# A change to a kernel

A Trainium2 kernel in raw Bass. Each change is traced through the code before it is run; then its result is given, and at the end why.

## The inputs

From the reference program:

~~~python
D_MODEL = 1024
BATCH = 1
SEQ = 256
DEPTH = 2
HEAD_DIM = 64
NA_HEADS = 8
DIFF_HEADS = 4
GQA_Q_HEADS = 8
GQA_KV_HEADS = 2
BRANCH_WIDTH = 512
N_BRANCHES = 3
D_FF = 2816
GRID_W = 64
NA_WIN_ROWS = 8
NA_WIN_COLS = 16
WINDOW = 128
BLOCK = 128
T5_BUCKETS = 32
T5_MAX_DIST = 128
T5_HEADS = DIFF_HEADS + GQA_Q_HEADS
NEG_INF = -1e30
EPS = 1e-6
PROJ_SPLITS = (
    NA_HEADS * HEAD_DIM, NA_HEADS * HEAD_DIM, NA_HEADS * HEAD_DIM,
    DIFF_HEADS * 2 * HEAD_DIM, DIFF_HEADS * 2 * HEAD_DIM, DIFF_HEADS * 2 * HEAD_DIM,
    GQA_Q_HEADS * HEAD_DIM, GQA_KV_HEADS * HEAD_DIM, GQA_KV_HEADS * HEAD_DIM,
)
W_IN_COLS = sum(PROJ_SPLITS)
PROJ_OFFSETS = tuple(sum(PROJ_SPLITS[:i + 1]) for i in range(len(PROJ_SPLITS) - 1))
CHUNK = 64
N_MEM = 256
N_A_LAYERS = DEPTH // 2
N_B_LAYERS = DEPTH - N_A_LAYERS
MAIN_WIDTH = 3 * D_MODEL // 4
MEM_WIDTH = D_MODEL // 4
MIX_WIDTH = MAIN_WIDTH + MEM_WIDTH
HG_HEAD_DIM = 128
HG_HEADS = MAIN_WIDTH // HG_HEAD_DIM
MEM_HEADS = 4
def setup_inputs(seed=0):
    out = dict(first_inputs(seed))
    for name, value in second_inputs(seed + 1).items():
        if name != "x":
            out[name + "_2"] = value
    return out
def setup_inputs(seed=0):
    import zlib
    import numpy as np
    out = dict(_drawn_inputs(seed))
    spreads = {}
    factors = {'b_gate': 8.0,
     'na_rpb': 3.627,
     'diff_subln_g': 3.693,
     'gqa_sink': 8.0,
     'ffn1_norm_2': 4.724,
     'mix_norm_2': 3.891,
     'mem_norm_2': 8.0,
     'mem_q_gain_2': 8.0,
     'mem_k_gain_2': 8.0,
     'hgrn_o_gain_2': 5.566,
     'fox_q_gain_2': 25.037,
     'kv_norm_2': 8.0,
     'fox_f_bias_2': 5.952,
     'fox_k_gain_2': 21.96,
     'ffn2_norm_2': 5.561}
    for name, (base, spread) in spreads.items():
        noise = np.random.default_rng([zlib.crc32(name.encode()), seed]).standard_normal(out[name].shape)
        drawn = base * np.exp(spread * noise) if base else spread * noise
        out[name] = __import__('jax').numpy.asarray(drawn.astype(out[name].dtype))
    for name, factor in factors.items():
        out[name] = (out[name] * factor).astype(out[name].dtype)
    return out
~~~

## The kernel

This version passes the check below. Parts that the changes do not touch are left out, as marked.

~~~python
import math
from contextlib import ExitStack
import numpy as np
import concourse.bass as bass
from concourse import mybir
F32 = mybir.dt.float32
F32R = mybir.dt.float32r
ALU = mybir.AluOpType
ACT = mybir.ActivationFunctionType
AX_X = mybir.AxisListType.X
P = 128
D_MODEL = 1024
SEQ = 256
DEPTH = 2
D_FF = 2816
KT = D_MODEL // P
FT = D_FF // P
TT = SEQ // P
HD = 64
EPS = 1e-6
SCALE = HD ** -0.5
NEG = -1e30
GRID_W = 64
RING = 4
# ... lines 25 to 27 left out
C_ID, C_BLK, C_PRE, C_ONE, C_NAM, C_SEG, C_LEFT, C_HM, C_CAUS, C_HOT, C_GM, C_END = np.cumsum(
    [0, P, P, P, P, GRID_W, 7 * P, P, 8 * P, TT * SEQ, 512, 512]).tolist()
R_NORM, R_FINAL, R_FFN1, R_MIX, R_MEM, R_KV, R_FFN2 = 0, 48, 56, 72, 88, 104, 112
R_BG, R_LB, R_HG, R_SUB, R_MQ, R_MK, R_FQ, R_FK, R_FB = 0, 48, 54, 55, 57, 59, 61, 62, 63
# ... lines 32 to 74 left out
        self.fill = [0] * 8
        self.o = 0
        self.link = 0
    def use(self, bank):
        self.fill[bank] += 1
        return self.fill[bank]
# ... lines 81 to 89 left out
def mixed_transformer(nc, A, C, out):
    def k_tiles(w):
        return w.rearrange("(k p) n -> p k n", p=P)
    ffn_w = [(A["ffn_w_gate"][l, j], A["ffn_w_up"][l, j], A["ffn_w_down"][l, j])
# ... lines 94 to 111 stand in the diff
                 + [("gqa", 8 + j, 8 * P + (j // 2) * HD) for j in range(4)])
# ... lines 113 to 117 left out
    t5_tab = nc.dram_tensor("t5_tab", [12, 512], F32).ap()
    rpb_tab = nc.dram_tensor("rpb_tab", [DEPTH, 120, P], F32).ap()
    with ExitStack() as ctx:
        def sb(name, shape, dt=F32):
            return ctx.enter_context(nc.sbuf_tensor(name, shape, dt))
        def sem(name):
            return ctx.enter_context(nc.semaphore(name))
# ... lines 125 to 129 left out
        xT = sb("xT", [P, KT, SEQ])
        sq = sb("sq", [P, KT, SEQ])
        h = sb("h", [P, KT, 2 * SEQ], F32R)
        rstd = sb("rstd", [P, SEQ])
        accT = sb("accT", [P, 2, 2, SEQ])
        cst = sb("cst", [P, C_SEG])
        rows = sb("rows", [P, 2, P])
        cols = sb("cols", [P, 2, P])
# ... lines 138 to 160 left out
        K = 1024
# ... lines 162 to 169 left out
        kdup = at("kdup", 24 * K, [P, 2, SEQ])
# ... lines 171 to 174 left out
        biasr = at("biasr", 71 * K, [P, 4, 3 * P])
# ... lines 176 to 186 left out
        hcst = at("hcst", 48 * K, [P, 16 * P])
# ... lines 188 to 199 left out
        fz = at("fz", 80 * K, [P, 4, SEQ])
        fln = at("fln", 84 * K, [P, TT, P])
        fdn = at("fdn", 85 * K, [P, TT, 12])
        caus = at("caus", 85 * K + 256, [P, TT, SEQ])
        ps = ctx.enter_context(nc.psum_tensor("ps", [P, 8, 512], F32))
        ident, blk, pre, one = (cst[:, c:c + P] for c in (C_ID, C_BLK, C_PRE, C_ONE))
        gain = lambda tile, row: cols[:, tile, row:row + 1]
        hcs = lambda c: c - C_SEG
        raw_in = [sem(f"raw_in{i}") for i in range(RING)]
        hi_done, lo_done = sem("hi_done"), sem("lo_done")
# ... lines 210 to 221 stand in the diff
        y_hi, y_lo = sem("y_hi"), sem("y_lo")
        gate_done = sem("gate_done")
        qn_sq, qn_rs, qn_done = sem("qn_sq"), sem("qn_rs"), sem("qn_done")
        f_gate, lf_done = sem("f_gate"), sem("lf_done")
        hx_ready, hs_ready, ho_sq, ho_rs, ho_n, hx_copied = (sem(x) for x in (
            "hx_ready", "hs_ready", "ho_sq", "ho_rs", "ho_n", "hx_copied"))
        bias_in = [sem(f"bias_in{i}") for i in range(4)]
        bias_masked = sem("bias_masked")
        nat_in = [sem("nat_in0"), sem("nat_in1")]
        cst_in, hot_in, vec_in, hcst_in, tab_out = sem("cst_in"), sem("hot_in"), sem("vec_in"), sem("hcst_in"), sem("tab_out")
        zeroed, small_in, small_exp, small_done, nat_turned, t5_done = (sem(x) for x in (
# ... lines 233 to 239 stand in the diff
                (0, R_FINAL, 0, A["final_g"].rearrange("(k p) -> k p", p=P)),
                (0, R_FFN1, 0, A["ffn1_norm_2"].rearrange("l (k p) -> (l k) p", p=P)),
# ... lines 242 to 314 left out
        def _(pool):
# ... lines 316 to 329 left out
            pool.wait_ge(small_in, 16 * DEPTH)
            pool.dma_start(rpb_tab.rearrange("l r c -> r l c"), rpbp[0:120, :, :]).then_inc(tab_out, 16)
# ... lines 332 to 376 stand in the diff
            mm = nc.tensor.matmul
            def fill(b):
# ... lines 379 to 384 stand in the diff
                if not isinstance(e, int) or e >= 2:
                    pe.wait_ge(acc_free, e - 1)
            def product(dst, r, col, rhs, first, last):
                mm(dst, whi[:, r, col:col + P], rhs, start=first, stop=False, skip_group_check=True)
                return mm(dst[:, 0:SEQ], wlo[:, r, col:col + P], rhs[:, 0:SEQ], start=False, stop=last,
                          skip_group_check=True)
# ... lines 391 to 400 stand in the diff
                    elif mid:
                        mid()
            def h_in(k):
# ... lines 404 to 466 left out
            for kind, *arg in PLAN:
                if kind == "load":
# ... lines 469 to 472 left out
                    for j in range(4):
                        for k in (2 * j, 2 * j + 1):
                            for t in range(TT):
                                last = nc.tensor.transpose(ps[:, 4 + j, (k % 2) * SEQ + t * P:(k % 2) * SEQ + (t + 1) * P],
                                                           natl[:, arg[0], t, k * P:(k + 1) * P], ident)
# ... lines 478 to 497 stand in the diff
                    n.g += 2
# ... lines 499 to 531 stand in the diff
                            for kk in range(4):
                                k = 4 * (s % 6) + kk if s < 5 else 4 * (s - 6) + kk
# ... lines 534 to 541 stand in the diff
                    n.x += 4
                elif kind == "mix":
# ... lines 544 to 741 left out
        def _(act_e):
# ... lines 743 to 745 left out
            def split(g, gr):
                if isinstance(g, int) and g >= TOTAL:
                    return
                act_e.wait_ge(raw_in[gr % RING], 4 * g + (16 - 4 * (gr % RING)))
# ... lines 750 to 767 stand in the diff
                    fn(d, src, ACT.Ln, bias=epsc[:, 0:1], scale=1.0 / width).then_inc(drained[b], 1)
                for b in drains:
                    act_e.wait_ge(drained[b], n.fill[b])
                fn(dst, dst, ACT.Exp, scale=-0.5).then_inc(done, 1)
# ... lines 772 to 829 left out
            for kind, *arg in PLAN:
# ... lines 831 to 848 stand in the diff
                elif kind == "mem":
# ... lines 850 to 858 left out
                elif kind == "ffn":
# ... lines 860 to 885 left out
                    n.e += FT
                    n.c += FT
# ... lines 888 to 907 stand in the diff
                    l = arg[0]
                    mid, end = unit_steps(MIX_UNITS, Lmix, PTmix, ymix, lambda k: k)
                    for s in range(27):
# ... lines 911 to 914 left out
                            rows_out(vnat[:, :, v * P:v * P + m], ps[:, 6, 0:TT * m].rearrange("p (t n) -> p t n", t=TT))
# ... lines 916 to 927 stand in the diff
                            end(MIX_STEPS.index(s))
# ... lines 929 to 933 left out
                elif kind == "branch":
                    Lw = Lmix[:, 0].rearrange("p c a n -> p (c a n)")
                    for s in range(6):
# ... lines 937 to 943 left out
                        if s == 2:
# ... lines 945 to 951 stand in the diff
                    n.e += 6
                    n.h += 1
                elif kind == "out":
                    for s in range(4):
# ... lines 956 to 961 stand in the diff
                    n.x += 4
                elif kind == "hgrn":
# ... lines 964 to 1094 left out
        def _(dve):
            n = Place()
            v = nc.vector
            def link(ins):
                n.link += 1
                ins.then_inc(dve_link, 1)
                dve.wait_ge(dve_link, n.link)
            def split(g, gr):
                if isinstance(g, int) and g >= TOTAL:
                    return
                dve.wait_ge(hi_done, g + 1)
                v.tensor_tensor(wlo[:, gr % RING, :], raw[:, gr % RING, :], whi[:, gr % RING, :].bitcast(F32), ALU.subtract)\
# ... lines 1107 to 1115 stand in the diff
                dve.wait_ge(qn_rs, n.q)
                v.scalar_tensor_tensor(dst, dst, g_col, qn[:, :, :], ALU.mult, ALU.mult).then_inc(qn_done, 1)
# ... lines 1118 to 1120 left out
            def unit_steps(units, L, y, ytile, layer=0):
# ... lines 1122 to 1170 left out
                def end(k):
# ... lines 1172 to 1191 left out
                    if 0 <= k - 2 < len(units) and units[k - 2][0] != "diff":
# ... lines 1193 to 1195 left out
                        if units[k - 2][0] == "fox":
                            v.tensor_tensor(yt[:, SEQ:], sq[:, k - 2, :], yt[:, 0:SEQ].bitcast(F32), ALU.subtract).then_inc(y_lo, 1)
                        else:
# ... lines 1199 to 1205 stand in the diff
            link(v.tensor_copy(cols[:, :, :].rearrange("p a n -> p (a n)"), ps[:, 4, 0:SEQ]))
            dve.wait_ge(filled[5], 1)
            v.tensor_tensor(t5s[0:12, :], ps[0:12, 5, :], hot[0:12, 512:1024], ALU.add).then_inc(t5_done, 1)
            lam4 = lamp[:, :, :, :].rearrange("p l (a b) n -> p l a b n", b=2)
            for l in range(DEPTH):
                link(v.tensor_tensor(lam4[:, l, :, 0, :], lam4[:, l, :, 0, :], lam4[:, l, :, 1, :], ALU.mult))
                link(v.tensor_reduce(lamw[:, l, 0:2], lam4[:, l, :, 0, :], AX_X, ALU.add))
# ... lines 1213 to 1218 stand in the diff
            link(v.reciprocal(lbc[:, 2, :], lbc[:, 1, :]))
            link(v.tensor_tensor(lbc[:, 1, :], lbc[:, 1, :], lbc[:, 2, :], ALU.mult))
# ... lines 1221 to 1231 left out
            for kind, *arg in PLAN:
                if kind == "load":
                    for j in range(4):
                        dve.wait_ge(nat_turned, n.x + j + 1)
                        if n.x:
                            dve.wait_ge(h_lo, 4 * n.h)
                        v.tensor_copy(xT[:, 2 * j:2 * j + 2, :].rearrange("p a n -> p (a n)"), ps[:, 4 + j, :]).then_inc(x_ready, 1)
                    n.x += 4
                elif kind == "stats":
# ... lines 1241 to 1260 stand in the diff
                    for k in range(KT):
                        ins = v.scalar_tensor_tensor(xT[:, k, :], xT[:, k, :], gain(0, R_FINAL + k), rstd[:, :], ALU.mult, ALU.mult)
                        if k % 2:
                            ins.then_inc(x_ready, 1)
                    n.x += 4
                elif kind == "mem":
# ... lines 1267 to 1272 left out
                    n.e += 2
# ... lines 1274 to 1285 stand in the diff
                        dve.wait_ge(act_hi, q0 + i + 1)
                        a_t = act[:, bass.ds(2 * i, 2), :]
                        v.tensor_tensor(a_t[:, :, SEQ:], b1, a_t[:, :, 0:SEQ].bitcast(F32), ALU.subtract).then_inc(act_lo, 1)
# ... lines 1289 to 1316 stand in the diff
                    l = arg[0]
                    mid, end = unit_steps(MIX_UNITS, Lmix, ymix, lambda k: k, l)
                    for s in range(27):
# ... lines 1320 to 1334 left out
                        elif s == 14:
# ... lines 1336 to 1338 left out
                            for g_ in range(2):
                                src = slice(HD * g_, HD * g_ + HD)
# ... lines 1341 to 1347 stand in the diff
                            n.post += 1
                            dve.wait_ge(z_post, n.post)
# ... lines 1350 to 1358 left out
                elif kind == "branch":
                    Lw = Lmix[:, 0].rearrange("p c a n -> p (c a n)")
                    d4 = sq[:, 4:8, :].rearrange("p a n -> p (a n)")
                    for s in range(6):
# ... lines 1363 to 1379 left out
                        v.tensor_tensor(gt, ps[:, b:b + 2, :].rearrange("p b (a n) -> p (b a) n", a=2), gt, ALU.mult)\
                            .then_inc(acc_free, 1)
                        if s >= 2:
                            dve.wait_ge(acc_free, n.e + s + 1)
                            g0_ = gates[:, j:j + 4, :]
# ... lines 1385 to 1391 stand in the diff
                    n.g += 6
                    n.e += 6
                    n.h += 1
                elif kind == "out":
                    for s in range(4):
# ... lines 1397 to 1406 stand in the diff
                    n.x += 4
                elif kind == "hgrn":
# ... lines 1409 to 1504 left out
                elif kind == "kv":
                    for s in range(7):
# ... lines 1507 to 1512 left out
                        elif s < 6:
# ... lines 1514 to 1521 stand in the diff
                    n.c += 7
# ... lines 1523 to 1608 left out
~~~

## The check

Each version is built for the chip and then run in the instruction-level simulator with its race detector on. The run must end, and the outputs must be finite and agree with the reference within bounds. A version can fail by a data race, a semaphore race, a deadlock, NaN or inf, wrong values, a read of memory that it has not written, or a refusal by the build. The simulator fills memory that was never written with NaN and refuses most reads of bytes that still belong to an earlier tile.

## Change 1, to the kernel above

~~~diff
--- before.py
+++ after.py
@@ -94,18 +94,19 @@
              for l in range(DEPTH) for j in range(2)]
     ffn_w += [(A[j + "_w_gate_2"][l], A[j + "_w_up_2"][l], A[j + "_w_down_2"][l])
               for l in range(DEPTH) for j in ("ffn1", "ffn2")]
-    PLAN = [("load", 0), ("stats",), ("norm", 0, R_MEM), ("mem", 0), ("norm", 0, R_MEM + KT), ("mem", 1), ("load", 1)]
+    PLAN = [("load", 0), ("stats",), ("norm", R_MEM), ("mem", 0), ("norm", R_MEM + KT), ("mem", 1), ("load", 1)]
     for l in range(DEPTH):
-        PLAN += [("stats",), ("norm", 0, R_NORM + 24 * l), ("ffn", 2 * l),
-                 ("stats",), ("norm", 0, R_NORM + 24 * l + 8), ("mix", l), ("branch", l), ("out", l),
-                 ("stats",), ("norm", 0, R_NORM + 24 * l + 16), ("ffn", 2 * l + 1)]
-    PLAN += [("stats",), ("final",),
-             ("stats",), ("norm", 0, R_FFN1), ("ffn", 4),
-             ("stats",), ("norm", 0, R_MIX), ("hgrn",), ("out", 2),
-             ("stats",), ("norm", 0, R_FFN2), ("ffn", 5),
-             ("stats",), ("norm", 0, R_KV), ("kv",), ("norm", 0, R_FFN1 + KT), ("kvpost",), ("ffn", 6),
-             ("stats",), ("norm", 0, R_MIX + KT), ("fox",), ("out", 3),
-             ("stats",), ("norm", 0, R_FFN2 + KT), ("ffn", 7), ("store",)]
+        g = R_NORM + 24 * l
+        PLAN += [("stats",)] + ([("normed",)] if l else [("norm", g)]) + [("ffn", 2 * l, g + 8)]
+        PLAN += [("stats",), ("normed",), ("mix", l), ("branch", l), ("out", l, g + 16)]
+        PLAN += [("stats",), ("normed",), ("ffn", 2 * l + 1, None if l else g + 24)]
+    PLAN += [("stats", "now"), ("final",),
+             ("stats",), ("norm", R_FFN1), ("ffn", 4, R_MIX),
+             ("stats",), ("normed",), ("hgrn",), ("out", 2, R_FFN2),
+             ("stats",), ("normed",), ("ffn", 5, R_KV),
+             ("stats",), ("normed",), ("kv",), ("norm", R_FFN1 + KT), ("kvpost",), ("ffn", 6, R_MIX + KT),
+             ("stats",), ("normed",), ("fox",), ("out", 3, R_FFN2 + KT),
+             ("stats",), ("normed",), ("ffn", 7, None), ("store",)]
     SLOTS = {"mem": 2, "ffn": FFN_SLOTS, "mix": 27, "branch": 6, "out": 4, "hgrn": 13, "kv": 7, "fox": 7}
     TOTAL = sum(SLOTS.get(p[0], 0) for p in PLAN)
     MIX_UNITS = ([("na", j, j * P) for j in range(4)] + [("diff", 4 + j, (4 + j) * P) for j in range(4)]
@@ -210,12 +211,12 @@
         slot_done = sem("slot_done")
         acc_copied, acc_free = sem("acc_copied"), sem("acc_free")
         z_post = sem("z_post")
-        x_ready, sq_ready = sem("x_ready"), sem("sq_ready")
+        x_ready, summed, pool_link = sem("x_ready"), sem("summed"), sem("pool_link")
         sum_done, rstd_ready = sem("sum_done"), sem("rstd_ready")
-        hf_ready, h_hi, h_lo = sem("hf_ready"), sem("h_hi"), sem("h_lo")
+        merged, h_hi, h_lo = sem("merged"), sem("h_hi"), sem("h_lo")
         silu_done, up_ready, prod_ready = sem("silu_done"), sem("up_ready"), sem("prod_ready")
         act_hi, act_lo = sem("act_hi"), sem("act_lo")
-        down_done, down_copied = sem("down_done"), sem("down_copied")
+        down_done = sem("down_done")
         filled = [sem(f"filled{i}") for i in range(8)]
         drained = [sem(f"drained{i}") for i in range(8)]
         l_ready, p_exp, p_ready = sem("l_ready"), sem("p_exp"), sem("p_ready")
@@ -233,7 +234,7 @@
             "zeroed", "small_in", "small_exp", "small_done", "nat_turned", "t5_done"))
         lb_ready, fz_ready, fz_log, fl_ready = sem("lb_ready"), sem("fz_ready"), sem("fz_log"), sem("fl_ready")
         o_ready = sem("o_ready")
-        act_link, dve_link, pool_link = sem("act_link"), sem("dve_link"), sem("pool_link")
+        act_link, dve_link = sem("act_link"), sem("dve_link")
         out_sem = sem("out_sem")
         block = ctx.enter_context(nc.Block())
         vecs = [(0, R_NORM, 0, A["norm_g"].rearrange("l j (k p) -> (l j k) p", p=P)),
@@ -332,45 +333,62 @@
             pool.wait_ge(t5_done, 1)
             pool.dma_start(t5_tab, t5s[0:12, :]).then_inc(tab_out, 16)
             pool.wait_ge(tab_out, 32)
-            n_bias, n_in, n_masked = 0, [0] * 4, 0
+            n_bias, n_in = 0, [0] * 4
             freed = []
-            for l in range(DEPTH):
-                s = 24 * l
-                for u, (kind, j, _) in enumerate(MIX_UNITS):
-                    for c in range(1 if kind == "diff" else 2):
-                        r = n_bias % 4
-                        if n_bias >= 4:
-                            pool.wait_ge(l_ready, freed[n_bias - 4])
-                        dst = biasr[:, r, :]
-                        if n_bias == 0:
-                            pool.wait_ge(slot_done, 4)
-                        if kind == "na":
-                            for b in range(2):
-                                row = (2 * j + c) * 15 + 4 + b
-                                src = bass.AP(rpb_tab.tensor, (l * 120 + row) * P, [[1, GRID_W], [P, 6], [1, GRID_W]])
-                                pool.dma_start(biasr[b * 64:b * 64 + 64, r, :].rearrange("p (i k) -> p i k", i=6), src)\
-                                    .then_inc(bias_in[r], 16)
-                            n_in[r] += 32
-                            pool.wait_ge(bias_in[r], n_in[r])
-                            tile = dst.rearrange("p (i k) -> p i k", i=6)
-                            mask = cst[:, C_NAM:C_NAM + GRID_W]
-                            nc.gpsimd.tensor_tensor(tile, tile, bass.AP(mask.tensor, mask.offset, [mask.ap[0], [0, 6], [1, GRID_W]]),
-                                                    ALU.add).then_inc(bias_masked, 1)
+            def link(ins):
+                n.link += 1
+                ins.then_inc(pool_link, 1)
+                pool.wait_ge(pool_link, n.link)
+            tt = nc.gpsimd.tensor_tensor
+            for kind, *arg in PLAN:
+                if kind in ("load", "ffn", "out", "final"):
+                    n.x += 4
+                if kind == "stats":
+                    square, total = sq[:, 0:2, :], sq[:, 2:4, :]
+                    for j in range(4):
+                        pool.wait_ge(x_ready, n.x - 3 + j)
+                        x2 = xT[:, 2 * j:2 * j + 2, :]
+                        if j == 0:
+                            link(tt(total, x2, x2, ALU.mult))
                         else:
-                            head = j - 4 if kind == "diff" else 4 + 2 * (j - 8) + c
-                            src = bass.AP(t5_tab.tensor, head * 512, [[1, P], [1, 3 * P]])
-                            pool.dma_start(dst, src).then_inc(bias_in[r], 16)
-                            n_in[r] += 16
-                        n_bias += 1
-                        freed.append(s + 2 * u + (2 if kind == "diff" else c + 1))
-            before, g = {}, 0
-            for kind, *arg in PLAN:
-                before[(kind, *arg)] = g
-                g += SLOTS.get(kind, 0)
-            pool.wait_ge(slot_done, before["ffn", 3])
-            pool.dma_start(hcst[:, :], C[:, C_SEG:C_CAUS]).then_inc(hcst_in, 16)
-            pool.wait_ge(slot_done, before["ffn", 5])
-            pool.dma_start(caus[:, :, :], C[:, C_CAUS:C_HOT].rearrange("p (a n) -> p a n", a=TT)).then_inc(hcst_in, 16)
+                            link(tt(square, x2, x2, ALU.mult))
+                            link(tt(total, total, square, ALU.add))
+                    tt(sq[:, 2, :], sq[:, 2, :], sq[:, 3, :], ALU.add).then_inc(sum_done, 1)
+                elif kind == "mix":
+                    l = arg[0]
+                    s = 24 * l
+                    for u, (what, j, _) in enumerate(MIX_UNITS):
+                        for c in range(1 if what == "diff" else 2):
+                            r = n_bias % 4
+                            if n_bias >= 4:
+                                pool.wait_ge(l_ready, freed[n_bias - 4])
+                            dst = biasr[:, r, :]
+                            if what == "na":
+                                for b in range(2):
+                                    row = (2 * j + c) * 15 + 4 + b
+                                    src = bass.AP(rpb_tab.tensor, (l * 120 + row) * P, [[1, GRID_W], [P, 6], [1, GRID_W]])
+                                    pool.dma_start(biasr[b * 64:b * 64 + 64, r, :].rearrange("p (i k) -> p i k", i=6), src)\
+                                        .then_inc(bias_in[r], 16)
+                                n_in[r] += 32
+                                pool.wait_ge(bias_in[r], n_in[r])
+                                tile = dst.rearrange("p (i k) -> p i k", i=6)
+                                mask = cst[:, C_NAM:C_NAM + GRID_W]
+                                tt(tile, tile, bass.AP(mask.tensor, mask.offset, [mask.ap[0], [0, 6], [1, GRID_W]]), ALU.add)\
+                                    .then_inc(bias_masked, 1)
+                            else:
+                                head = j - 4 if what == "diff" else 4 + 2 * (j - 8) + c
+                                src = bass.AP(t5_tab.tensor, head * 512, [[1, P], [1, 3 * P]])
+                                pool.dma_start(dst, src).then_inc(bias_in[r], 16)
+                                n_in[r] += 16
+                            n_bias += 1
+                            freed.append(s + 2 * u + (2 if what == "diff" else c + 1))
+                elif (kind, *arg[:1]) == ("ffn", 3):
+                    pool.wait_ge(slot_done, n.g)
+                    pool.dma_start(hcst[:, :], C[:, C_SEG:C_CAUS]).then_inc(hcst_in, 16)
+                elif (kind, *arg[:1]) == ("ffn", 5):
+                    pool.wait_ge(slot_done, n.g)
+                    pool.dma_start(caus[:, :, :], C[:, C_CAUS:C_HOT].rearrange("p (a n) -> p a n", a=TT)).then_inc(hcst_in, 16)
+                n.g += SLOTS.get(kind, 0)
         @block.tensor
         def _(pe):
             n = Place()
@@ -379,6 +397,12 @@
                 if n.fill[b]:
                     pe.wait_ge(drained[b], n.fill[b])
                 n.use(b)
+            stats_due = []
+            def statistics():
+                fill(4)
+                n.n += 1
+                pe.wait_ge(sum_done, n.n)
+                mm(ps[:, 4, 0:SEQ], one, sq[:, 2, :], start=True, stop=True).then_inc(filled[4], 1)
             def weights(g):
                 pe.wait_ge(lo_done, g + 1)
             def acc_bank(e):
@@ -391,10 +415,18 @@
             def slot(g, gr, e, er, rhs, nts=(0, 1), mid=None, waits=None):
                 weights(g)
                 acc_bank(e)
+                if waits and len(nts) == 2:
+                    for k in range(KT):
+                        waits(k)
+                        for nt in nts:
+                            last = product(ps[:, 2 * (er % 2) + nt, :], gr % RING, k * SEQ + nt * P, rhs[:, k, :], k == 0, k == KT - 1)
+                    last.then_inc(slot_done, 1)
+                    if stats_due:
+                        stats_due.pop()
+                        statistics()
+                    return
                 for nt in nts:
                     for k in range(KT):
-                        if waits and nt == nts[0]:
-                            waits(k)
                         last = product(ps[:, 2 * (er % 2) + nt, :], gr % RING, k * SEQ + nt * P, rhs[:, k, :], k == 0, k == KT - 1)
                     if nt == nts[-1]:
                         last.then_inc(slot_done, 1)
@@ -478,20 +510,17 @@
                         last.then_inc(nat_turned, 1)
                     n.x += 4
                 elif kind == "stats":
-                    fill(4)
-                    for k in range(KT):
-                        if k % 2 == 0:
-                            pe.wait_ge(sq_ready, 4 * n.n + k // 2 + 1)
-                        last = mm(ps[:, 4, 0:SEQ], one, sq[:, k, :], start=k == 0, stop=k == KT - 1)
-                    last.then_inc(filled[4], 1)
-                    n.n += 1
+                    if arg:
+                        statistics()
+                    else:
+                        stats_due.append(1)
                 elif kind == "final":
                     n.x += 4
-                elif kind == "norm":
+                elif kind in ("norm", "normed"):
                     n.h += 1
                 elif kind == "mem":
                     for s in range(2):
-                        slot(n.g + s, n.g + s, n.e + s, n.e + s, h, waits=h_in)
+                        slot(n.g + s, n.g + s, n.e + s, n.e + s, h, waits=h_in if s == 0 else None)
                     pe.wait_ge(acc_free, n.e + 2)
                     turn_rows(sq[:, 0:2, :], 2)
                     qk_norm()
@@ -499,33 +528,41 @@
                     n.e += 2
                 elif kind == "ffn":
                     for m in range(2):
-                        slot(n.g + m, n.g + m, n.e + m, n.e + m, h, waits=h_in)
+                        slot(n.g + m, n.g + m, n.e + m, n.e + m, h, waits=h_in if m == 0 else None)
                     def pair(i, j):
                         for m in range(2):
                             slot(n.g + 2 + 2 * i + m, n.g + 2 + 2 * j + m, n.e + 2 + 2 * i + m, n.e + m, h)
                     ring_loop(pe, FT // 2 - 1, pair)
                     n.g += FT
                     n.e += FT
-                    for b in range(4, 8):
-                        if n.fill[b]:
-                            pe.wait_ge(drained[b], n.fill[b])
+                    def down(nt):
+                        return ps[:, 2 * ((n.e + nt // 2) % 2) + nt % 2 if nt < 4 else nt, :]
                     for s in range(FT // 2):
                         weights(n.g + s)
                         r = (n.g + s) % RING
-                        if s == 5:
+                        if s == 0:
+                            for m in range(2):
+                                pe.wait_ge(acc_free, n.e - 1 + m)
+                                for k in range(4):
+                                    if m == 0 and k % 2 == 0:
+                                        pe.wait_ge(act_lo, FT // 2 * n.f + k // 2 + 1)
+                                    for nt in (2 * m, 2 * m + 1):
+                                        last = product(down(nt), r, k * 512 + nt * P, act[:, k, :], k == 0, False)
+                        elif s == 5:
                             pe.wait_ge(act_lo, FT // 2 * (n.f + 1))
+                            for b in range(4, 8):
+                                if n.fill[b]:
+                                    pe.wait_ge(drained[b], n.fill[b])
                             for nt in range(KT):
-                                if nt == 4:
-                                    pe.wait_ge(acc_free, n.e)
                                 for kk in range(2):
-                                    last = product(ps[:, (4 + nt) % 8, :], r, kk * D_MODEL + nt * P, act[:, 20 + kk, :],
+                                    last = product(down(nt), r, kk * D_MODEL + nt * P, act[:, 20 + kk, :],
                                                    nt >= 4 and kk == 0, nt < 4 and kk == 1)
                                 if nt in (1, 3):
                                     last.then_inc(down_done, 1)
                         elif s == 10:
                             for nt in range(4):
                                 for kk in range(4):
-                                    last = product(ps[:, nt, :], r, kk * 512 + nt * P, act[:, 16 + kk, :], False, kk == 3)
+                                    last = product(down(4 + nt), r, kk * 512 + nt * P, act[:, 16 + kk, :], False, kk == 3)
                                 if nt == 1:
                                     last.then_inc(down_done, 1)
                         else:
@@ -534,8 +571,7 @@
                                 if s < 5 and k % 2 == 0:
                                     pe.wait_ge(act_lo, FT // 2 * n.f + k // 2 + 1)
                                 for nt in range(4):
-                                    last = product(ps[:, nt + (4 if s < 5 else 0), :], r, kk * 512 + nt * P, act[:, k, :],
-                                                   s < 5 and k == 0, False)
+                                    last = product(down(nt + (0 if s < 5 else 4)), r, kk * 512 + nt * P, act[:, k, :], False, False)
                         last.then_inc(slot_done, 1)
                     n.g += FT // 2
                     n.f += 1
@@ -750,18 +786,28 @@
                 if not isinstance(g, int) or g >= RING:
                     act_e.wait_ge(slot_done, g - (RING - 1))
                 fn(whi[:, gr % RING, :], raw[:, gr % RING, :], ACT.Copy).then_inc(hi_done, 1)
-            def copy_out(g, c, e, er, bias=None, only=None):
+            stats_due = []
+            def statistics():
+                n.use(4)
+                n.n += 1
+                rsqrt(rstd[:, :], [(rstd[:, :], ps[:, 4, 0:SEQ])], D_MODEL, [4], rstd_ready)
+            def norm_pair(j, row):
+                act_e.wait_ge(x_ready, n.x + j + 1)
+                for k in (2 * j, 2 * j + 1):
+                    last = fn(h[:, k, 0:SEQ], xT[:, k, :], ACT.Copy, scale=gain(0, row + k))
+                last.then_inc(h_hi, 1)
+            def copy_out(g, c, e, er, only=None):
                 if guard[c % 2]:
                     act_e.wait_ge(*guard[c % 2])
                 act_e.wait_ge(slot_done, g + 1)
                 b = 2 * (er % 2)
-                if bias is not None:
-                    fn(accT[:, c % 2, 0, :], ps[:, b, SEQ:], ACT.Identity, bias=bias[0])
-                    fn(accT[:, c % 2, 1, :], ps[:, b + 1, SEQ:], ACT.Identity, bias=bias[1]).then_inc(acc_copied, 1)
-                elif only is not None:
+                if only is not None:
                     fn(accT[:, c % 2, only, :], ps[:, b + only, SEQ:], ACT.Copy).then_inc(acc_copied, 1)
                 else:
                     fn(accT[:, c % 2, :, :], ps[:, b:b + 2, SEQ:], ACT.Copy).then_inc(acc_copied, 1)
+                if stats_due:
+                    stats_due.pop()
+                    statistics()
             def rsqrt(dst, srcs, width, drains, done):
                 for b, (d, src) in zip(drains, srcs):
                     act_e.wait_ge(filled[b], n.fill[b])
@@ -831,18 +877,19 @@
                 if kind == "load":
                     n.x += 4
                 elif kind == "stats":
+                    if arg:
+                        statistics()
+                    else:
+                        stats_due.append(1)
+                elif kind == "norm":
                     if n.g:
                         act_e.wait_ge(slot_done, n.g)
+                    n.x -= 4
                     for j in range(4):
-                        act_e.wait_ge(x_ready, n.x - 3 + j)
-                        fn(sq[:, 2 * j:2 * j + 2, :], xT[:, 2 * j:2 * j + 2, :], ACT.Square).then_inc(sq_ready, 1)
-                    n.use(4)
-                    n.n += 1
-                    rsqrt(rstd[:, :], [(rstd[:, :], ps[:, 4, 0:SEQ])], D_MODEL, [4], rstd_ready)
-                elif kind == "norm":
-                    for j in range(4):
-                        act_e.wait_ge(hf_ready, 4 * n.h + j + 1)
-                        fn(h[:, 2 * j:2 * j + 2, 0:SEQ], sq[:, 2 * j:2 * j + 2, :], ACT.Copy).then_inc(h_hi, 1)
+                        norm_pair(j, arg[0])
+                    n.x += 4
+                    n.h += 1
+                elif kind == "normed":
                     n.h += 1
                 elif kind == "final":
                     n.x += 4
@@ -888,20 +935,10 @@
                     n.f += 1
                     for s in range(FT // 2):
                         split(n.g + s + AHEAD, n.g + s + AHEAD)
-                        if s in (5, 10):
-                            for m in range(2):
-                                j = 2 * (s // 10) + m
-                                if j == 0:
-                                    act_e.wait_ge(act_lo, FT // 2 * n.f)
-                                elif j >= 2:
-                                    act_e.wait_ge(x_ready, n.x + j - 1)
-                                if j == 3:
-                                    act_e.wait_ge(slot_done, n.g + s + 1)
-                                else:
-                                    act_e.wait_ge(down_done, 3 * (n.f - 1) + j + 1)
-                                b = (4, 6, 0, 2)[j]
-                                fn(accT[:, m], ps[:, b:b + 2, SEQ:], ACT.Copy, scale=0.5).then_inc(down_copied, 1)
-                    guard[:] = [(x_ready, n.x + 3), (x_ready, n.x + 4)]
+                        if s in (5, 10) and arg[1] is not None:
+                            for j in (s // 5 * 2 - 2, s // 5 * 2 - 1):
+                                norm_pair(j, arg[1])
+                    guard[:] = [(act_lo, FT // 2 * n.f)] * 2
                     n.g += FT // 2
                     n.x += 4
                 elif kind == "mix":
@@ -916,12 +953,14 @@
                         if s in MIX_STEPS:
                             mid(MIX_STEPS.index(s))
                         c = n.c + s
-                        bias = [gain(1, R_BG + 24 * l + 2 * (s - 15) + i) for i in range(2)] if s >= 15 else None
-                        copy_out(n.g + s, c, n.e + s, n.e + s, bias)
+                        copy_out(n.g + s, c, n.e + s, n.e + s)
                         guard[c % 2] = (acc_free, n.e + s + 1)
                         if s >= 15:
                             act_e.wait_ge(acc_free, n.e + s + 1)
-                            fn(accT[:, c % 2], accT[:, c % 2], ACT.Tanh, scale=0.5).then_inc(z_post, 1)
+                            for i in range(2):
+                                last = fn(accT[:, c % 2, i, :], accT[:, c % 2, i, :], ACT.Tanh, scale=0.5,
+                                          bias=gain(1, R_BG + 24 * l + 2 * (s - 15) + i))
+                            last.then_inc(z_post, 1)
                             n.post += 1
                             guard[c % 2] = (gate_done, n.post)
                         if s in MIX_STEPS:
@@ -945,7 +984,7 @@
                             act_e.wait_ge(ho_n, n.o)
                             fn(ymix[:, 4:8, 0:SEQ], sq[:, 4:8, :], ACT.Copy).then_inc(y_hi, 1)
                         if s >= 4:
-                            act_e.wait_ge(hf_ready, 4 * n.h + 2 * (s - 4) + 2)
+                            act_e.wait_ge(merged, 4 * arg[0] + 2 * (s - 4) + 2)
                             j = 4 * (s - 4)
                             fn(h[:, j:j + 4, 0:SEQ], gates[:, 8 + j:12 + j, :], ACT.Copy).then_inc(h_hi, 2)
                     n.g += 6
@@ -956,6 +995,12 @@
                         split(n.g + s + AHEAD, n.g + s + AHEAD)
                         copy_out(n.g + s, n.c + s, n.e + s, n.e + s)
                         guard[(n.c + s) % 2] = (x_ready, n.x + s + 1)
+                        if arg[0] >= 2:
+                            norm_pair(s, arg[1])
+                    if arg[0] < 2:
+                        act_e.wait_ge(slot_done, n.g + 4)
+                        for j in range(4):
+                            norm_pair(j, arg[1])
                     n.g += 4
                     n.e += 4
                     n.c += 4
@@ -1107,9 +1152,26 @@
                     .then_inc(lo_done, 1)
             def acc(er):
                 return ps[:, 2 * (er % 2):2 * (er % 2) + 2, 0:SEQ]
-            def add_up(dst, c, e, er):
+            def add_up(dst, c, e, er, cr=None, scaled=True, k=None):
                 dve.wait_ge(acc_copied, c + 1)
-                v.tensor_tensor(dst, acc(er), accT[:, (c if isinstance(c, int) else 0) % 2], ALU.add).then_inc(acc_free, 1)
+                ins = v.tensor_tensor(dst, acc(er), accT[:, (c if cr is None else cr) % 2], ALU.add)
+                if not scaled:
+                    ins.then_inc(acc_free, 1)
+                    return
+                ins.then_inc(summed, 1)
+                if k is None:
+                    n.v += 1
+                    k = n.v
+                dve.wait_ge(summed, k)
+                dve.wait_ge(rstd_ready, n.n)
+                v.tensor_tensor(dst, dst, rstd2, ALU.mult).then_inc(acc_free, 1)
+            rstd2 = bass.AP(rstd[:, :].tensor, rstd[:, :].offset, [rstd[:, :].ap[0], [0, 2], [1, SEQ]])
+            def norm_pair(j, row):
+                dve.wait_ge(h_hi, 4 * n.h + j + 1)
+                for k in (2 * j, 2 * j + 1):
+                    last = v.scalar_tensor_tensor(h[:, k, SEQ:], xT[:, k, :], gain(0, row + k), h[:, k, 0:SEQ].bitcast(F32),
+                                                  ALU.mult, ALU.subtract)
+                last.then_inc(h_lo, 1)
             def qk_norm(dst, g_col):
                 n.q += 1
                 n.use(7)
@@ -1199,7 +1261,7 @@
                             v.tensor_tensor(yt[:, SEQ:], ps[:, 7, 0:SEQ], yt[:, 0:SEQ].bitcast(F32), ALU.subtract)\
                                 .then_inc(drained[7], 1)
                 return mid, end
-            n.bias, n.masked, n.bias_in, n.y_hi = 0, 0, [0] * 4, 0
+            n.bias, n.masked, n.bias_in, n.y_hi, n.v = 0, 0, [0] * 4, 0, 0
             n.use(4)
             n.use(5)
             dve.wait_ge(filled[4], 1)
@@ -1213,6 +1275,8 @@
                 lam_init = 0.8 - 0.6 * math.exp(-0.3 * l)
                 link(v.tensor_scalar(gain(1, R_SUB + l), gain(1, R_SUB + l), 1.0 - lam_init, None, ALU.mult))
             link(v.tensor_scalar(sinkc[:, :, :], sinkc[:, :, :], -1.0, None, ALU.mult))
+            halves = cols[:, 1, R_BG:R_BG + 48]
+            link(v.tensor_scalar(halves, halves, 0.5, None, ALU.mult))
             lb = cols[:, 1, R_LB:R_LB + 6]
             v.tensor_tensor(lbc[:, 0, :], lb, lb, ALU.subtract).then_inc(lb_ready, 1)
             dve.wait_ge(small_exp, 1)
@@ -1241,20 +1305,10 @@
                     n.use(4)
                     n.n += 1
                 elif kind == "norm":
-                    dve.wait_ge(rstd_ready, n.n)
-                    if n.g:
-                        dve.wait_ge(slot_done, n.g)
-                    if n.fill[6]:
-                        dve.wait_ge(filled[6], n.fill[6])
-                    for k in range(KT):
-                        ins = v.scalar_tensor_tensor(sq[:, k, :], xT[:, k, :], gain(arg[0], arg[1] + k), rstd[:, :], ALU.mult, ALU.mult)
-                        if k % 2:
-                            ins.then_inc(hf_ready, 1)
                     for j in range(4):
-                        dve.wait_ge(h_hi, 4 * n.h + j + 1)
-                        ht = h[:, 2 * j:2 * j + 2, :]
-                        v.tensor_tensor(ht[:, :, SEQ:], sq[:, 2 * j:2 * j + 2, :], ht[:, :, 0:SEQ].bitcast(F32), ALU.subtract)\
-                            .then_inc(h_lo, 1)
+                        norm_pair(j, arg[0])
+                    n.h += 1
+                elif kind == "normed":
                     n.h += 1
                 elif kind == "final":
                     dve.wait_ge(rstd_ready, n.n)
@@ -1274,12 +1328,13 @@
                     n.c += 2
                 elif kind == "ffn":
                     q0 = FT // 2 * n.f
+                    b0, b1 = accT[:, n.c % 2], accT[:, (n.c + 1) % 2]
+                    def gate_sums(i):
+                        add_up(b0, n.c + 2 * i, None, n.e, n.c, k=n.v + 2 * i + 1)
                     def pair(i, j):
-                        g, gr, e, er, c = n.g + 2 * i, n.g + 2 * j, n.e + 2 * i, n.e, n.c
-                        b0, b1 = accT[:, c % 2], accT[:, (c + 1) % 2]
-                        dve.wait_ge(acc_copied, n.c + 2 * i + 2)
-                        v.tensor_tensor(b1, acc(er + 1), b1, ALU.add).then_inc(acc_free, 1)
-                        dve.wait_ge(acc_free, e + 2)
+                        g, gr = n.g + 2 * i, n.g + 2 * j
+                        add_up(b1, n.c + 2 * i + 1, None, n.e + 1, n.c + 1, k=n.v + 2 * i + 2)
+                        dve.wait_ge(acc_free, n.e + 2 * i + 2)
                         dve.wait_ge(silu_done, q0 + i + 1)
                         v.tensor_tensor(b1, b0, b1, ALU.mult).then_inc(prod_ready, 1)
                         split(g + 1 + AHEAD, gr + 1 + AHEAD)
@@ -1289,28 +1344,31 @@
                         if not isinstance(i, int) or i < FT // 2 - 1:
                             gate_sums(i + 1)
                             split(g + 2 + AHEAD, gr + 2 + AHEAD)
-                    def gate_sums(i):
-                        b0 = accT[:, n.c % 2]
-                        dve.wait_ge(acc_copied, n.c + 2 * i + 1)
-                        v.tensor_tensor(b0, acc(n.e), b0, ALU.add).then_inc(acc_free, 1)
                     split(n.g + AHEAD, n.g + AHEAD)
                     gate_sums(0)
                     ring_loop(dve, FT // 2, pair)
                     n.g += FT
                     n.e += FT
                     n.c += FT
+                    n.v += FT
                     n.f += 1
                     for s in range(FT // 2):
                         split(n.g + s + AHEAD, n.g + s + AHEAD)
                         if s in (5, 10):
-                            for m in range(2):
-                                j = 2 * (s // 10) + m
-                                dve.wait_ge(down_copied, 4 * (n.f - 1) + j + 1)
-                                b = (4, 6, 0, 2)[j]
+                            pair = (s // 5 * 2 - 2, s // 5 * 2 - 1)
+                            for j in pair:
+                                if j < 3:
+                                    dve.wait_ge(down_done, 3 * (n.f - 1) + j + 1)
+                                else:
+                                    dve.wait_ge(slot_done, n.g + s + 1)
+                                b = 2 * ((n.e + j) % 2) if j < 2 else 2 * j
                                 x2 = xT[:, 2 * j:2 * j + 2, :]
-                                link(v.tensor_tensor(accT[:, m], accT[:, m], x2, ALU.add))
-                                v.scalar_tensor_tensor(x2, ps[:, b:b + 2, 0:SEQ], 0.5, accT[:, m], ALU.mult, ALU.add)\
-                                    .then_inc(x_ready, 1)
+                                t = accT[:, j % 2]
+                                link(v.scalar_tensor_tensor(t, ps[:, b:b + 2, SEQ:], 0.5, x2, ALU.mult, ALU.add))
+                                v.scalar_tensor_tensor(x2, ps[:, b:b + 2, 0:SEQ], 0.5, t, ALU.mult, ALU.add).then_inc(x_ready, 1)
+                            if arg[1] is not None:
+                                for j in pair:
+                                    norm_pair(j, arg[1])
                     n.g += FT // 2
                     n.x += 4
                 elif kind == "mix":
@@ -1341,7 +1399,9 @@
                                 for half in range(2):
                                     v.tensor_tensor(kdup[HD * half:HD * half + HD, g_, :], ps[src, b, 0:SEQ],
                                                     accT[src, c % 2, 0, :], ALU.add)
-                            v.tensor_tensor(sq[:, 0, :], ps[:, b + 1, 0:SEQ], accT[:, c % 2, 1, :], ALU.add).then_inc(acc_free, 1)
+                            link(v.tensor_tensor(sq[:, 0, :], ps[:, b + 1, 0:SEQ], accT[:, c % 2, 1, :], ALU.add))
+                            v.tensor_tensor(kdup[:, :, :], kdup[:, :, :], rstd2, ALU.mult)
+                            v.tensor_tensor(sq[:, 0, :], sq[:, 0, :], rstd[:, :], ALU.mult).then_inc(acc_free, 1)
                         else:
                             t = accT[:, c % 2]
                             add_up(t, c, e, e)
@@ -1385,7 +1445,7 @@
                             if i == 2:
                                 link(v.tensor_tensor(g0_, g0_, gt, ALU.add))
                             else:
-                                v.tensor_tensor(gt, g0_, gt, ALU.add).then_inc(hf_ready, 2)
+                                v.tensor_tensor(gt, g0_, gt, ALU.add).then_inc(merged, 2)
                                 dve.wait_ge(h_hi, 4 * n.h + 2 * (s - 4) + 2)
                                 v.tensor_tensor(h[:, j:j + 4, SEQ:], gt, h[:, j:j + 4, 0:SEQ].bitcast(F32), ALU.subtract)\
                                     .then_inc(h_lo, 2)
@@ -1397,10 +1457,15 @@
                         split(n.g + s + AHEAD, n.g + s + AHEAD)
                         c, e = n.c + s, n.e + s
                         t = accT[:, c % 2]
-                        add_up(t, c, e, e)
+                        add_up(t, c, e, e, scaled=False)
                         dve.wait_ge(acc_free, e + 1)
                         x2 = xT[:, 2 * s:2 * s + 2, :]
                         v.tensor_tensor(x2, x2, t, ALU.add).then_inc(x_ready, 1)
+                        if arg[0] >= 2:
+                            norm_pair(s, arg[1])
+                    if arg[0] < 2:
+                        for j in range(4):
+                            norm_pair(j, arg[1])
                     n.g += 4
                     n.e += 4
                     n.c += 4
@@ -1514,8 +1579,8 @@
                             add_up(sq[:, 2 * (s - 3):2 * (s - 3) + 2, :], c, e, e)
                         else:
                             dve.wait_ge(acc_copied, c + 1)
-                            v.tensor_tensor(fz[:, 0, :], ps[:, 2 * (e % 2) + 1, 0:SEQ], accT[:, c % 2, 1, :], ALU.add)\
-                                .then_inc(acc_free, 1)
+                            link(v.tensor_tensor(fz[:, 0, :], ps[:, 2 * (e % 2) + 1, 0:SEQ], accT[:, c % 2, 1, :], ALU.add))
+                            v.tensor_tensor(fz[:, 0, :], fz[:, 0, :], rstd[:, :], ALU.mult).then_inc(acc_free, 1)
                     n.use(6)
                     n.g += 7
                     n.e += 7
~~~

### Trace

1. Hunks in order.
- PLAN: `norm` loses its tile argument, `normed` appears, `ffn` and `out` carry a gain row.
- Semaphores: `sq_ready` and `down_copied` go, `hf_ready` becomes `merged`, `summed` is new.
- Pool: follows PLAN, squares `xT` into `sq[:, 0:4]`, and issues the bias, `hcst` and `caus` DMAs by stage.
- PE: one statistics matmul into bank 4 after a stage's first slot; first slot k-outer; down banks renumbered.
- ACT: statistics inside `copy_out`, `norm_pair` writes h hi, new guard after ffn, gate bias moved into Tanh.
- DVE: `add_up` scales by `rstd2`, `norm_pair` writes h lo, down sums read PSUM directly, biases halved, `kdup` and `fz` scaled.

2. Algebra. h now holds x*gain without rstd. rstd is constant over channels, so scaling the product's columns gives the same result. `add_up` scales by default; `out` passes `scaled=False`, because its rhs is not normalised. Slot 14 and the last `kv` slot scale by hand. The gate was tanh(0.5(z+b)); it is now scale 0.5 with bias `halves` = 0.5b, covering the 48 columns from R_BG. The hgrn and fox bodies are left out.

3. Pool sum. At j=0, `total` = x2*x2 in `sq[:, 2:4]`. For j=1..3, `square` goes to `sq[:, 0:2]` and is added, each instruction linked. Then `sq[:, 2]` += `sq[:, 3]` raises `sum_done` by 1. PE waits `sum_done` >= n.n and reads `sq[:, 2]`. Partitions stay within one core. No Pool operand is in PSUM. Pool's `n` and any earlier use of `pool_link` lie in left-out lines.

4. Can Pool overwrite `sq` that PE still transposes in `mem`, now that the `filled[6]` wait is gone? Pool's next statistics wait for `x_ready` of load 1. That follows `nat_turned`, raised by PE transposes issued after `turn_rows(sq[:, 0:2, :], 2)`. The Trainium skill says matmuls complete in program order, so the read is over.

5. Can the unscaled write in `add_up` hit `sq` while Pool works? Only a stage's first `add_up` precedes the rstd wait. In `kv` the `sq` targets begin at slot 3, and in mix slot 14 is late; both follow a DVE wait on rstd. The `mem` slot that targets `sq[:, 0:2]` is not printed. That point stays unproved, with no printed collision.

6. Deadlock around statistics. PE finishes slot 0, which needs h, its split weights (`lo_done`) and an earlier `acc_free`; h needs `x_ready` and the cols gains. PE then waits for Pool, whose statistics wait on other engines only for `x_ready`. ACT copies slot 0, then waits `filled[4]`. DVE's first `add_up` waits `rstd_ready`. There is no cycle: slot 1 uses the other bank pair, and slot 2 waits for `acc_free`, which comes after rstd. Pool could be held inside mix by `l_ready`, yet its mix statistics come before the biases and its next statistics come after the last bias. For `stats now`, ffn 3 has raised four `x_ready`, so Pool proceeds and `final` follows.

7. Counters. In `norm`, ACT sets n.x back by 4 and waits n.x+1..n.x+4, already reached. In ffn, n.x is not yet raised, so the waits are for its own four sums. `h_hi` uses 4*n.h+j+1, with n.h raised by the later `normed`. `merged` rises by 4 per layer: layer 0 waits 2 and 4, layer 1 waits 6 and 8. `summed` in ffn: gate i needs n.v+2i+1, up i needs n.v+2i+2. i=0 gives 1 and 2, i=5 gives 11 and 12, i=10 gives 21 and 22, and n.v rises by 22.

8. Down banks with n.e even: nt 0,1 use banks 0,1; nt 2,3 use banks 2,3; nt 4..7 use banks 4..7. At s=0, m=0 waits `acc_free` n.e-1, which frees pair n.e%2; m=1 waits n.e. At s=5 banks 0..3 stop, banks 4..7 start after `drained`, and `down_done` rises by two. s=6..9 accumulate, and s=10 stops with one more. DVE waits 3(f-1)+1, +2, +3, then `slot_done`, and reads b = 0, 2, 4, 6 (odd n.e swaps the first two consistently).

9. Can the next stage overwrite those banks before DVE has read them? `norm_pair` for 0 and 1 follows both reads of banks 0..3, and the first slot waits for h of k=0 before any product. Bank 4 is written by `statistics` after all four h waits, hence after `norm_pair(3)`. In ffn 3, with None, `sum_done` needs all four `x_ready`. Both routes order it.

10. ACT's guard after ffn is only `act_lo` 11*n.f, while DVE later uses `accT` for t. Does the next `copy_out` race? It also waits for the next stage's first `slot_done`, which needs h lo of all pairs, and ACT itself has waited `x_ready` n.x+4. Every read of t is complete.

11. h and `xT` hazards. `out` 0 and 1 read h, and ACT waits `slot_done` n.g+4 before writing it. `out` 2 and 3 write h after each `x_ready`; their rhs is in left-out lines, though the code separates these cases on purpose. `xT` is rewritten by load 1 only after `h_lo` 4*n.h, and DVE has by then waited rstd, so Pool's reads are over. rstd is rewritten only after new `x_ready` values, issued by DVE behind its last rstd use; `kv` and ffn 6 share one rstd and one x.

12. Slot 14: four `kdup` writes, then a linked `sq` write whose wait covers the earlier ones, since the Trainium skill describes VectorE's queue as strict FIFO. Scaling follows, and `acc_free` comes last. `fz` is linked the same way. `rstd2` has a zero step on its middle dimension and shape [P,2,SEQ], matching each visible dst. ACT Copy with a [P,1] scale is a documented operand form.

13. DMA timing. Biases now go out later than the former `slot_done` 4, so they meet no new live data, and reuse still waits `l_ready`. `hcst` and `caus` wait for the same slot totals, since Pool's n.g sums SLOTS.

14. Forecast: no certain fault is found. The riskiest new access is the reuse of banks 0..3 and `accT` after the down product, closed by `waits(k)` standing before the first product and by ACT's `x_ready` waits. Residual doubt lies in left-out lines: the first ffn `copy_out` on ACT, and the first `add_up` targets.

Verdict before the run: it passes the check (chance of passing: 77 in 100).

### Result

The version passed the check.

## Why change 1 passed

A near version failed with a data race:

~~~text
PsumBankConflict: PSUM bank conflict (core 0): DVE READ(ps) and the earlier PE WRITE(ps) both use PSUM bank 0, partitions 0-31, and nothing orders them: the earlier instruction is PE instruction #1233 and engine DVE is only synchronized with PE instructions through #1215.
Prior Instruction I-2113 :  PE Matmult out=[dt.float32@ps_set:[[4096, 128], [1, 256]]] in=[dt.float32r@h_set:[[4096, 128], [1, 256]], dt.float32r@wlo_50_set+2048:[[8192, 128], [1, 128]]] start_tensor_calc=False stop_tensor_calc=False tile_size=(128, 128) tile_position=(0, 0) 
[cut]
~~~

From that version to this one (the hunks that bear on the fault; 3 others are left out):

~~~diff
--- before.py
+++ after.py
@@ -536,17 +536,25 @@
                     n.g += FT
                     n.e += FT
-                    for b in range(4, 8):
-                        if n.fill[b]:
-                            pe.wait_ge(drained[b], n.fill[b])
+                    def down(nt):
+                        return ps[:, 2 * ((n.e + nt // 2) % 2) + nt % 2 if nt < 4 else nt, :]
                     for s in range(FT // 2):
                         weights(n.g + s)
                         r = (n.g + s) % RING
-                        if s == 5:
+                        if s == 0:
+                            for m in range(2):
+                                pe.wait_ge(acc_free, n.e - 1 + m)
+                                for k in range(4):
+                                    if m == 0 and k % 2 == 0:
+                                        pe.wait_ge(act_lo, FT // 2 * n.f + k // 2 + 1)
+                                    for nt in (2 * m, 2 * m + 1):
+                                        last = product(down(nt), r, k * 512 + nt * P, act[:, k, :], k == 0, False)
+                        elif s == 5:
                             pe.wait_ge(act_lo, FT // 2 * (n.f + 1))
+                            for b in range(4, 8):
+                                if n.fill[b]:
+                                    pe.wait_ge(drained[b], n.fill[b])
                             for nt in range(KT):
-                                if nt == 4:
-                                    pe.wait_ge(acc_free, n.e)
                                 for kk in range(2):
-                                    last = product(ps[:, (4 + nt) % 8, :], r, kk * D_MODEL + nt * P, act[:, 20 + kk, :],
+                                    last = product(down(nt), r, kk * D_MODEL + nt * P, act[:, 20 + kk, :],
                                                    nt >= 4 and kk == 0, nt < 4 and kk == 1)
                                 if nt in (1, 3):
@@ -555,5 +563,5 @@
                             for nt in range(4):
                                 for kk in range(4):
-                                    last = product(ps[:, nt, :], r, kk * 512 + nt * P, act[:, 16 + kk, :], False, kk == 3)
+                                    last = product(down(4 + nt), r, kk * 512 + nt * P, act[:, 16 + kk, :], False, kk == 3)
                                 if nt == 1:
                                     last.then_inc(down_done, 1)
@@ -564,6 +572,5 @@
                                     pe.wait_ge(act_lo, FT // 2 * n.f + k // 2 + 1)
                                 for nt in range(4):
-                                    last = product(ps[:, nt + (4 if s < 5 else 0), :], r, kk * 512 + nt * P, act[:, k, :],
-                                                   s < 5 and k == 0, False)
+                                    last = product(down(nt + (0 if s < 5 else 4)), r, kk * 512 + nt * P, act[:, k, :], False, False)
                         last.then_inc(slot_done, 1)
                     n.g += FT // 2
@@ -1355,5 +1362,5 @@
                                 else:
                                     dve.wait_ge(slot_done, n.g + s + 1)
-                                b = (4, 6, 0, 2)[j]
+                                b = 2 * ((n.e + j) % 2) if j < 2 else 2 * j
                                 x2 = xT[:, 2 * j:2 * j + 2, :]
                                 t = accT[:, j % 2]
~~~

The fragile place is the handover from an ffn's down product to the next stage's first slot. That slot needs only h pair 0 before its first write to its bank pair, and it now runs k-outer, so both banks are written that early. In an ffn with a gain row, pair 0 is ready after the s == 5 work, while sums j = 2 and 3 are still to come.

This version gives the early sums the accumulator banks: `b = 2 * ((n.e + j) % 2) if j < 2 else 2 * j`. DVE therefore reads banks 0 to 3 before `norm_pair(0)` raises `h_lo`, and the later sums sit in banks 4 to 7.

The near version used `(4, 6, 0, 2)[j]`, so j = 2 and 3 read banks 0 to 3 after pair 0 was released. Its message names a PE write to bank 0 with h at offset 0, `wlo` at +2048 (ring slot 1, k = 0), 256 columns and start False. That is the second matmul of `product` in a first slot. The DVE read is the j = 2 sum by count: its `down_done` wait covers the product at s == 10, nt == 1. After it come 16 matmuls for nt 2 and 3 and then the first two of the next slot, which is the distance from #1215 to #1233. `acc_free` does not cover that sum, since its two instructions raise only `dve_link` and `x_ready`.

The deciding rule comes from the message: two engines on one bank and the same partitions must be ordered. The Trainium skill's PSUM page also calls this a hardware error. The clean order is a simulator result, not run on a chip.

The trace in hindsight. Step 9 decided it: "`norm_pair` for 0 and 1 follows both reads of banks 0..3, and the first slot waits for h of k=0 before any product". The numbers in step 8 support it: `acc_free` at n.e-1 frees pair n.e%2, and DVE's bank formula matches `down`. One remark in step 7 is too broad: in `norm` the `x_ready` values are "already reached" only for the one after `mem` 0 and the one after `kv`. After `load` and `final`, ACT has no earlier printed wait on them, so `norm_pair` really waits for DVE there, and the counts are still right. Steps 3 and 5 leave Pool's `n` and the `mem` target on left-out lines. Step 11 guesses at the rhs of `out` 2 and 3. Step 14 leaves the first ffn `copy_out` open. The pass shows no failure from these in the simulator, but does not display their lines.

To carry over. When a first slot is made to start on the first part of its input, check that the wait for that part, or another wait before the slot's first write such as the one on the bank-free semaphore, follows every read of the PSUM banks the slot overwrites, including reads that never raise the bank-free semaphore.
